# A change to a kernel

A Trainium2 kernel in Tile. Each change is traced through the code before it is run; then its result is given, and at the end why.

## The inputs

From the reference program:

~~~python
D_MODEL = 1024
BATCH = 1
SEQ = 512
DEPTH = 1
ROPE_THETA = 500000.0
NORM_EPS = 1e-6
MLA_HEADS = 8
MLA_NOPE = 64
MLA_ROPE = 32
MLA_V = 64
KV_LORA = 4 * MLA_V
Q_LORA = 3 * KV_LORA
ATTN_Q_BLOCK = 128
MOBA_HEADS = 8
MOBA_HD = 64
MOBA_ROT = MOBA_HD // 4
MOBA_BLOCK = 256
MOBA_TOPK = 3
MOBA_Q_CHUNK = 32
N_GROUPS = 4
EXPERTS_PER_GROUP = 8
N_EXPERTS = N_GROUPS * EXPERTS_PER_GROUP
EXPERT_TOPK = 2
EXPERT_FF = 256
EXPERT_BLOCK = 256
IN_SPLITS = (Q_LORA, KV_LORA, MLA_ROPE,
             MOBA_HEADS * MOBA_HD, MOBA_HEADS * MOBA_HD, MOBA_HEADS * MOBA_HD,
             D_MODEL, D_MODEL)
IN_WIDTH = sum(IN_SPLITS)
kernel_name = 'hybrid_mla_moba_hmoe_block'
_drawn_inputs = setup_inputs
def setup_inputs(seed: int = 0) -> dict:
    key = jax.random.key(seed)
    ks = jax.random.split(key, 20)
    f32 = jnp.float32
    L = DEPTH
    def dense(k, shape, fan_in):
        return jax.random.normal(k, shape, f32) * fan_in ** -0.5
    def gain(k, shape):
        return 1.0 + 0.02 * jax.random.normal(k, shape, f32)
    return {
        'x': jax.random.normal(ks[0], (BATCH, SEQ, D_MODEL), f32),
        'attn_norm': gain(ks[1], (L, D_MODEL)),
        'w_in': dense(ks[2], (L, D_MODEL, IN_WIDTH), D_MODEL),
        'q_norm': gain(ks[3], (L, Q_LORA)),
        'w_uq': dense(ks[4], (L, Q_LORA, MLA_HEADS * (MLA_NOPE + MLA_ROPE)), Q_LORA),
        'kv_norm': gain(ks[5], (L, KV_LORA)),
        'w_ukv': dense(ks[6], (L, KV_LORA, MLA_HEADS * (MLA_NOPE + MLA_V)), KV_LORA),
        'w_o_mla': dense(ks[7], (L, MLA_HEADS * MLA_V, D_MODEL), MLA_HEADS * MLA_V),
        'w_o_moba': dense(ks[8], (L, MOBA_HEADS * MOBA_HD, D_MODEL), MOBA_HEADS * MOBA_HD),
        'w_out': dense(ks[9], (L, D_MODEL, D_MODEL), D_MODEL),
        'ffn_norm': gain(ks[10], (L, D_MODEL)),
        'w_router_group': dense(ks[11], (L, D_MODEL, N_GROUPS), D_MODEL),
        'b_router_group': 0.01 * jax.random.normal(ks[12], (L, N_GROUPS), f32),
        'w_router_expert': dense(ks[13], (L, N_GROUPS, D_MODEL, EXPERTS_PER_GROUP), D_MODEL),
        'b_router_expert': 0.01 * jax.random.normal(ks[14], (L, N_GROUPS, EXPERTS_PER_GROUP), f32),
        'w_exp_gate': dense(ks[15], (L, N_EXPERTS, D_MODEL, EXPERT_FF), D_MODEL),
        'w_exp_up': dense(ks[16], (L, N_EXPERTS, D_MODEL, EXPERT_FF), D_MODEL),
        'w_exp_down': dense(ks[17], (L, N_EXPERTS, EXPERT_FF, D_MODEL), EXPERT_FF),
        'final_norm': gain(ks[18], (D_MODEL,)),
    }
def setup_inputs(seed=0):
    import zlib
    import numpy as np
    out = dict(_drawn_inputs(seed))
    spreads = {}
    factors = {'attn_norm': 4.088,
     'q_norm': 5.575,
     'kv_norm': 8.0,
     'b_router_group': 27.408,
     'b_router_expert': 29.28,
     'final_norm': 8.433,
     'ffn_norm': 8.0}
    for name, (base, spread) in spreads.items():
        noise = np.random.default_rng([zlib.crc32(name.encode()), seed]).standard_normal(out[name].shape)
        drawn = base * np.exp(spread * noise) if base else spread * noise
        out[name] = jnp.asarray(drawn.astype(out[name].dtype))
    for name, factor in factors.items():
        out[name] = (out[name] * factor).astype(out[name].dtype)
    return out
~~~

## The kernel

This version passes the check below. Parts that the changes do not touch are left out, as marked.

~~~python
import math
from contextlib import ExitStack
import numpy as np
import concourse.bass as bass
import concourse.tile as tile
from concourse import mybir
from concourse.masks import make_identity
F32 = mybir.dt.float32
F32R = mybir.dt.float32r
BF16 = mybir.dt.bfloat16
F16 = mybir.dt.float16
I32 = mybir.dt.int32
U32 = mybir.dt.uint32
AF = mybir.ActivationFunctionType
ALU = mybir.AluOpType
AX = mybir.AxisListType
PSUM = bass.MemoryType.PSUM
P = 128
T = 512
NT = T // P
D = 1024
KD = D // P
QL, KVL, KR = 768, 256, 32
CC = QL + KVL + KR
H = 8
EPS = 1e-6
NEG = -1e30
NE = 32
NH = 20
class Layer:
    def __init__(self, ctx, tc, io):
        self.ctx, self.tc, self.nc, self.io = ctx, tc, tc.nc, io
    def evac_split(self, hi, lo, ps):
        nc = self.nc
        nc.scalar.copy(hi, ps)
        return nc.vector.tensor_tensor(lo, ps, hi.bitcast(F32), ALU.subtract)
    def rstd(self, ss, n):
        nc = self.nc
        r = self.small.tile([P, 1], F32, name="rstd", tag="rstd", bufs=4)
        nc.gpsimd.tensor_scalar(r, ss, 1.0 / n, EPS, ALU.mult, ALU.add)
        nc.gpsimd.tensor_tensor(r, r, self.mhalf, ALU.pow)
        return r
    def load_raw(self, src, shape):
        raw = self.wp.tile([P, *shape], F32, name="wraw", tag="wraw")
        self.last_raw = self.nc.sync.dma_start(raw, src)
        return raw
    def split(self, raw, gain=None):
        nc = self.nc
        hi = self.wp.tile(list(raw.shape), F32R, name="whi", tag="whi")
        lo = self.wp.tile(list(raw.shape), F32R, name="wlo", tag="wlo")
# ... lines 51 to 58 left out
        return hi, lo
    def load_split(self, src, shape, gain=None):
        return self.split(self.load_raw(src, shape), gain)
    def half(self, name, dt=F32, shape=(2048,)):
        return self.big.tile([P] + list(shape), dt, name=name, tag="big")
    def ktiles(self, name, dt=F32, n=2):
        hs = [self.half(name, dt, (4, T)) for _ in range(n)]
        return hs
    def proj(self, w, groups, act_hi, act_lo, ncols, evac, gain):
        nc = self.nc
        ps = [self.acc.tile([P, 512], F32, name="pacc", tag="acc") for _ in range(NT)]
# ... lines 70 to 86 left out
    def rope(self, dst, src, cc, ss, nh, half, f):
        nc = self.nc
        r = 2 * half
        t1 = self.rw.tile([P, nh, r], F32, name="rope1", tag="rope1", bufs=1)
        t2 = self.rw.tile([P, nh, r], F32, name="rope2", tag="rope2", bufs=1)
        def mul(o, a, b):
            nc.vector.scalar_tensor_tensor(o, a, f, b.unsqueeze(1).to_broadcast([P, nh, b.shape[1]]),
                                           ALU.mult, ALU.mult)
        mul(t1, src, cc)
        mul(t2[:, :, 0:half], src[:, :, half:r], ss[:, 0:half])
        mul(t2[:, :, half:r], src[:, :, 0:half], ss[:, half:r])
        nc.vector.tensor_tensor(dst, t1, t2, ALU.add)
    def setup(self):
        nc, tc, ctx, io = self.nc, self.tc, self.ctx, self.io
        self.const = ctx.enter_context(tc.tile_pool(name="const", bufs=1, side="left"))
        self.small = ctx.enter_context(tc.tile_pool(name="small", bufs=1, side="left"))
        self.big = ctx.enter_context(tc.tile_pool(name="big", bufs=16, side="left"))
        c = self.const
        self.ident = c.tile([P, P], F32, name="ident")
        make_identity(nc, self.ident)
        self.mhalf = c.tile([P, 1], F32, name="mhalf")
        nc.gpsimd.memset(self.mhalf, -0.5)
    def load_consts(self):
        nc, io, c = self.nc, self.io, self.rw
        self.mask = c.tile([P, T], BF16, name="mask", bufs=1)
        self.after(nc.gpsimd.dma_start(self.mask, io["mask"]), self.started)
        self.rt = c.tile([P, NT, 96], F32, name="ropet", bufs=1)
        self.load_late(self.rt, io["rope"].rearrange("(t p) c -> p t c", p=P))
        self.ccA = [self.rt[:, t, 0:32] for t in range(NT)]
        self.ssA = [self.rt[:, t, 32:64] for t in range(NT)]
        self.ccB = [self.rt[:, t, 64:80] for t in range(NT)]
        self.ssB = [self.rt[:, t, 80:96] for t in range(NT)]
    def normed_T(self):
# ... lines 120 to 127 left out
        warm = self.mp.tile([P, 512], F32, name="ptr", tag="m")
        for i in range(12):
            nc.tensor.transpose(warm[:, 0:P], self.ident, self.ident)
        E = mybir.EngineType
# ... lines 132 to 156 left out
    def norm_factor(self, r, x, junk, n):
        nc = self.nc
        nc.scalar.activation(junk, x, AF.Square, accum_out=r)
        self.norm_power(r, n)
    def norm_power(self, r, n):
        nc = self.nc
        nc.gpsimd.tensor_scalar(r, r, 1.0 / n, EPS, ALU.mult, ALU.add)
        nc.gpsimd.tensor_tensor(r, r, self.mhalf, ALU.pow)
    def transpose_split(self, src, nblk, dst, k0, t):
        nc = self.nc
        g = 0
        while g < nblk:
            n = min(4 - (k0 + g) % 4, nblk - g)
            ps = self.mp.tile([P, 512], F32, name="ptr", tag="m")
# ... lines 171 to 177 left out
    def w_in_view(self, c0, nc_):
        w = self.io["w_in"][0]
        def v(k0, nk):
            return w[k0 * P:(k0 + nk) * P, c0:c0 + nc_].rearrange("(j p) f -> p j f", p=P)
        return v
    def mla_compress(self):
# ... lines 184 to 186 left out
        W = CC // 3
        for ch in range(3):
            c0 = ch * W
            def evac(t, ps, c0=c0):
                n = min(W, D - c0)
                r = self.r[:, 0, t:t + 1]
                nc.scalar.mul(craw[t // 2][:, t % 2, c0:c0 + n], ps[:, :n], r)
                if n < W:
                    self.rope(self.kr[:, t].unsqueeze(1), ps[:, n:W].unsqueeze(1), self.ccA[t], self.ssA[t], 1, 16, r)
# ... lines 196 to 205 left out
        ps = self.mp.tile([P, 512], F32, name="ptr", tag="m")
# ... lines 207 to 210 left out
    def mla_qkv(self):
# ... lines 212 to 216 left out
        for ch in range(2):
            def evac(t, ps, ch=ch):
                pv = ps.rearrange("p (h c) -> p h c", c=128)
                kc = self.rw.tile([P, 4, 96], F32, name="kc", tag="rw")
                r = self.r[:, 2, t:t + 1]
                nc.vector.tensor_scalar(self.V[0][:, t, ch * 256:(ch + 1) * 256].rearrange("p (h c) -> p h c", c=64),
                                        pv[:, :, 64:128], r, None, ALU.mult)
                nc.scalar.mul(kc[:, :, 0:64], pv[:, :, 0:64], r)
                nc.gpsimd.tensor_copy(kc[:, :, 64:96], self.kr[:, t].unsqueeze(1).to_broadcast([P, 4, 32]))
                self.head_T(kc, self.kT[ch], t)
# ... lines 227 to 229 left out
        for ch in range(2):
            def evac(t, ps, ch=ch):
                pv = ps[:, :384].rearrange("p (h c) -> p h c", c=96)
                qr = self.rw.tile([P, 4, 96], F32, name="qr", tag="rw")
                r = self.r[:, 1, t:t + 1]
                nc.scalar.mul(qr[:, :, 0:64], pv[:, :, 0:64], r)
                self.rope(qr[:, :, 64:96], pv[:, :, 64:96], self.ccA[t], self.ssA[t], 4, 16, r)
                self.head_T(qr, self.qT[ch], t)
            self.proj(lambda k0, nk, ch=ch: wq[k0 * P:(k0 + nk) * P, ch * 384:(ch + 1) * 384]
                      .rearrange("(j p) f -> p j f", p=P), (3, 3), *self.cT, 384, evac, self.gc)
    def head_T(self, src, dst, t):
        nc = self.nc
        ps = self.mp.tile([P, 512], F32, name="ptr", tag="m")
        for h in range(4):
            nc.tensor.transpose(ps[0:96, h * P:(h + 1) * P], src[:, h], self.ident)
        nc.vector.tensor_copy(dst[0:96, :, t * P:(t + 1) * P],
                              ps[0:96].rearrange("p (a b) -> p a b", b=P))
    def moba_qkv(self):
# ... lines 248 to 250 left out
        for which in range(2):
            def evac(t, ps, which=which):
                pv = ps.rearrange("p (h c) -> p h c", c=64)
                qr = self.rw.tile([P, 8, 64], F32, name="qrb", tag="rw")
                r = self.r[:, 0, t:t + 1]
                nc.scalar.mul(qr[:, :, 16:64], pv[:, :, 16:64], r)
                self.rope(qr[:, :, 0:16], pv[:, :, 0:16], self.ccB[t], self.ssB[t], 8, 8, r)
                qf = qr.rearrange("p h c -> p (h c)")
                pt = self.mp.tile([P, 512], F32, name="ptr", tag="m")
                for m in range(4):
                    nc.tensor.transpose(pt[:, m * P:(m + 1) * P], qf[:, m * P:(m + 1) * P], self.ident)
                nc.vector.tensor_copy(self.QB[which][:, :, t * P:(t + 1) * P],
                                      pt.rearrange("p (a b) -> p a b", b=P))
            self.proj(self.w_in_view(CC + which * 512, 512), (4, 4), *self.hT, 512, evac, self.gx)
        def evac_v(t, ps):
            nc.scalar.mul(self.V[1][:, t, :], ps, self.r[:, 0, t:t + 1])
        self.proj(self.w_in_view(CC + 1024, 512), (4, 4), *self.hT, 512, evac_v, self.gx)
    def attention(self, br, pairs):
        nc = self.nc
        self.oT[br] = (self.half("oThi", F32R, (4, T)), self.half("oTlo", F32R, (4, T)))
        scale = (96 if br == 0 else 64) ** -0.5
        both = [self.acc.tile([P, 512], F32, name="pacc", tag="acc") for _ in range(2)] if br == 1 else None
        seen = None
        for m in pairs:
            O = self.op.tile([P, T], F32, name="O", tag="o")
            for i in range(NT):
                n = (i + 1) * P
                qs = slice(i * P, n)
                S = both or [self.mp.tile([P, 512], F32, name="S", tag="m") for _ in range(2)]
                for h in range(2):
                    if br == 0:
                        hh = 2 * m + h
                        q = self.qT[hh // 4][0:96, hh % 4, qs]
                        k = self.kT[hh // 4][0:96, hh % 4, 0:n]
                    else:
                        q = self.QB[0][64 * h:64 * h + 64, m, qs]
                        k = self.QB[1][64 * h:64 * h + 64, m, 0:n]
                    mm = nc.tensor.matmul(S[h][:, :n], q, k, start=True, stop=True)
                    if both and seen and h == 0:
                        self.after(mm, seen)
                PT = []
                for h in range(2):
                    E = self.rw.tile([P, T], F32, name="E", tag="E", bufs=4)
                    mx = self.small.tile([P, 1], F32, name="mx", tag="mx", bufs=8)
                    sm = self.small.tile([P, 1], F32, name="sm", tag="sm", bufs=8)
                    seen = nc.vector.tensor_tensor_reduce(out=E[:, :n], in0=S[h][:, :n], in1=self.mask[:, T - n:T],
                                                   scale=-scale, scalar=3e38, op0=ALU.add, op1=ALU.min,
                                                   accum_out=mx)
                    nc.scalar.activation(E[:, :n], E[:, :n], AF.Exp, bias=mx, scale=-1.0, accum_out=sm)
                    nc.vector.reciprocal(sm, sm)
                    nc.vector.tensor_scalar(E[:, :n], E[:, :n], sm, None, ALU.mult)
                    pt = self.mp.tile([P, 512], F32, name="ptr", tag="m")
                    for k in range(i + 1):
                        nc.tensor.transpose(pt[:, k * P:(k + 1) * P], E[:, k * P:(k + 1) * P], self.ident)
                    ptb = self.rw.tile([P, T], F32, name="PT", tag="PT", bufs=3)
                    if h == 0:
                        nc.scalar.copy(ptb[:, :n], pt[:, :n])
                    else:
                        nc.vector.tensor_copy(ptb[:, :n], pt[:, :n])
                    PT.append(ptb)
                for k in range(i + 1):
                    for h in range(2):
# ... lines 313 to 316 left out
    def gate_T(self, c0):
        nc = self.nc
        G = self.ktiles("gate")
        for ch in range(4):
            hi, lo = self.load_split(self.w_in_view(c0 + ch * 256, 256)(0, KD), (KD, 256), self.gx)
            for dd in range(2):
                d = ch * 2 + dd
                ds = slice(dd * P, (dd + 1) * P)
                ps = self.acc.tile([P, 512], F32, name="pacc", tag="acc")
# ... lines 326 to 331 left out
    def mix(self, Ga, Gb):
        nc, io = self.nc, self.io
        HT = T // 2
        self.mT = [[self.half(n, F32R, (KD, HT)) for _ in range(2)] for n in ("mThi", "mTlo")]
        for ch in range(4):
# ... lines 337 to 339 left out
            for dd in range(2):
# ... lines 341 to 343 left out
                for G, W, br in ((Ga, Wa, 0), (Gb, Wb, 1)):
                    g = G[d // 4][:, d % 4]
                    gs.append(g)
                    nc.scalar.activation(g, g, AF.Sigmoid)
                    ps = self.acc.tile([P, 512], F32, name="pacc", tag="acc")
# ... lines 349 to 352 left out
                    nc.vector.tensor_tensor(g, g, ps, ALU.mult)
                nc.vector.tensor_tensor(gs[0], gs[0], gs[1], ALU.add)
                for h in range(2):
                    m, hi, lo = gs[0][:, h * HT:(h + 1) * HT], self.mT[0][h][:, d], self.mT[1][h][:, d]
                    nc.scalar.copy(hi, m)
                    nc.vector.tensor_tensor(lo, m, hi.bitcast(F32), ALU.subtract)
    def attn_out(self):
# ... lines 360 to 365 left out
        def mm(ps, t, k, hi, lo):
            ah, al = (self.mT[i][t // 2][:, k, (t % 2) * P:(t % 2 + 1) * P] for i in range(2))
            nc.tensor.matmul(ps, ah, hi, start=k == 0, stop=False)
            nc.tensor.matmul(ps, ah, lo, start=False, stop=False)
            nc.tensor.matmul(ps, al, hi, start=False, stop=k == KD - 1)
        def add(t, ps, cs):
            nc.vector.tensor_tensor(self.x2[t][:, cs], self.x2[t][:, cs], ps, ALU.add)
        ps = [self.acc.tile([P, 512], F32, name="pacc", tag="acc") for _ in range(NT)]
        for g in range(2):
            hi, lo = self.load_split(w[:, 4 * g:4 * g + 4, 0:512], (4, 512))
            for t in range(NT):
                for k in range(4):
                    mm(ps[t], t, 4 * g + k, hi[:, k], lo[:, k])
                if g == 1:
                    add(t, ps[t], slice(0, 512))
        self.x2T = self.bl.tile([P, D], F32, name="x2T", tag="t4", bufs=1).rearrange("p (h c) -> p h c", h=2)
        ws = [self.load_split(w[:, :, c:c + 256], (KD, 256)) for c in (512, 768)]
        self.junk = self.bl.tile([P, D], F32, name="junk", tag="xg", bufs=1)
        self.hot = self.bl.tile([P, T], F32, name="hot", tag="S", bufs=1).rearrange("p (t s) -> p t s", s=P)
        units = [(p, t) for p in range(2) for t in range(NT)]
        lg = self.op.tile([P, T], F32, name="O", tag="o")
        self.lg = lg[:, 0:160].rearrange("p (t c) -> p t c", c=40)
        self.ix = lg[:, 160:176]
        E = mybir.EngineType
        with self.tc.manual_schedule(engines={E.PE, E.DVE, E.Activation, E.Pool}):
            R = {}
            for u in range(len(units) + 2):
                here = u < len(units)
                cur = R.get(u - 1)
                old = R.pop(u - 2, None)
                if here:
                    p, t = units[u]
                    hi, lo = ws[p]
                    ps = self.acc.tile([P, 512], F32, name="pacc", tag="acc")[:, 0:256]
                    for k in range(0, 3):
                        mm(ps, t, k, hi[:, k], lo[:, k])
                if u == len(units):
                    self.rows_T = [self.acc.tile([P, 512], F32, name="pacc", tag="acc") for _ in range(2)]
                    self.take_rows(0, range(4))
                if u == 2:
                    nc.scalar.activation(self.small.tile([P, 1], F32, name="exp"), self.x2[0][:, 0:1], AF.Exp, scale=0.0)
                if cur:
                    cur.squares()
                    cur.transposes()
                if here:
                    for k in range(3, 6):
                        mm(ps, t, k, hi[:, k], lo[:, k])
                if u == len(units):
                    self.take_rows(0, range(4, 6))
                if old and old.p:
                    old.ranks()
                if u == len(units):
                    self.take_rows(0, range(6, 8))
                if cur:
                    cur.products()
                if cur and cur.p:
                    cur.choose_group()
                if u == len(units):
                    self.take_rows(1, range(8))
                    self.take_rows(2, range(8))
                if u == len(units) + 1:
                    self.take_rows(3, range(8))
                if here:
                    for k in range(6, KD):
                        mm(ps, t, k, hi[:, k], lo[:, k])
                    add(t, ps, slice(512 + 256 * p, 768 + 256 * p))
                    R[u] = Route(self, p, t)
                if old and old.p:
                    old.slots()
                if cur and cur.p:
                    cur.choose_experts()
                if u == len(units):
                    self.rows = self.clean_rows()
                if old and old.p:
                    old.exps()
                if u == len(units) + 1:
                    self.first_rows()
                if old and old.p:
                    old.weights()
            nc.scalar.dma_start(self.Wd.rearrange("(t p) c -> p t c", p=P), self.W)
    def first_rows(self):
        nc = self.nc
        self.xT0 = self.new_xT()
        for g in range(2):
            self.scale_T(self.rows_T[g], self.xT0, g, 2)
        nc.scalar.activation(self.small.tile([P, 1], F32, name="silu"), self.mhalf, AF.Silu)
        self.xf = self.const.tile([P, NE // 2], F32, name="xf")
        self.xi = self.const.tile([P, NE // 2], I32, name="xi")
        nc.vector.tensor_copy(self.xf, self.ix)
        nc.gpsimd.tensor_scalar(self.xi, self.xf, 1024.0, None, ALU.add)
    def take_rows(self, t, blocks):
        for j in blocks:
            self.nc.tensor.matmul(self.rows_T[j // 4][:, j % 4 * P:(j % 4 + 1) * P],
                                  self.x2[t].rearrange("s (p j) -> s j p", j=KD)[:, j], self.hot[:, t],
                                  start=j % 4 == 0 and t == 0, stop=t == NT - 1, skip_group_check=True)
    def take_weights(self):
        nc = self.nc
        ps = self.mp.tile([P, 512], F32, name="ptr", tag="m")[:, 0:NE + 1]
        for t in range(NT):
            nc.tensor.matmul(ps, self.hot[:, t], self.W[:, t], start=t == 0, stop=t == NT - 1)
        return self.slot_weights(0, ps, nc.vector)
    def clean_rows(self):
        rows = self.new_rows()
        for r in rows:
            self.nc.gpsimd.memset(r, 0.0)
        return rows
    def new_rows(self):
        return (self.bl.tile([P, D], F32, name="xg", tag="xg", bufs=1),
                self.bl.tile([P, NE + 1], F32, name="wg", tag="wg", bufs=2))
    def load_late(self, dst, src):
        self.after(self.nc.sync.dma_start(dst, src), self.first_raw)
    def route_setup(self):
        nc, tc, io, c = self.nc, self.tc, self.io, self.const
        self.dram = dp = self.ctx.enter_context(tc.tile_pool(name="dram", bufs=1, space=bass.MemoryType.DRAM))
        self.x2d = dp.tile([T, D], F32, name="x2d")
        self.Wd = dp.tile([T, NE + 1], F32, name="Wd")
        self.wr = c.tile([P, KD, 40], F32, name="wr")
        nc.gpsimd.memset(self.wr, 0.0)
        self.load_late(self.wr[:, :, 0:4], io["w_router_group"][0].rearrange("(j p) g -> p j g", p=P))
        for g in range(4):
            self.load_late(self.wr[:, :, 8 + 8 * g:16 + 8 * g],
                              io["w_router_expert"][0, g].rearrange("(j p) e -> p j e", p=P))
        self.gpj = c.tile([P, KD], F32, name="gpj")
        self.load_late(self.gpj, io["ffn_norm"][0].rearrange("(p j) -> p j", p=P))
        gcol = c.tile([P, KD], F32, name="gcol")
        self.load_late(gcol, io["ffn_norm"][0].rearrange("(j p) -> p j", p=P))
        nc.vector.tensor_scalar(self.gpj, self.gpj, 32.0, None, ALU.mult)
        nc.vector.tensor_scalar(gcol, gcol, 32.0, None, ALU.mult)
        nc.vector.tensor_tensor(self.wr, self.wr, gcol.unsqueeze(2).to_broadcast([P, KD, 40]), ALU.mult)
        self.rb = c.tile([P, 40], F32, name="rb")
        nc.gpsimd.memset(self.rb, -3e38)
        self.load_late(self.rb[:, 0:4], io["b_router_group"][0:1, :].to_broadcast([P, 4]))
        self.load_late(self.rb[:, 8:40], io["b_router_expert"].rearrange("o g e -> o (g e)")
                          .to_broadcast([P, 32]))
        self.rc = c.tile([P, 33 + NT], F32, name="rc")
        self.load_late(self.rc, io["rconst"])
        self.iota32 = self.rc[:, 0:32]
        self.slot = self.rc[:, 32:33]
        self.token = self.rc[:, 33:33 + NT]
        self.tri = c.tile([P, 2, P], F16, name="tri")
        self.after(nc.gpsimd.dma_start(self.tri, io["tri"]), self.started)
        self.tm = c.tile([P, T], F16, name="tm")
        self.after(nc.gpsimd.dma_start(self.tm, io["tm"]), self.started)
        self.M = c.tile([P, NT, NE], F16, name="M")
        self.sq = c.tile([P, 2, NT], F32, name="sq")
        self.W = c.tile([P, NT, NE + 1], F32, name="W")
        self.iotaU = c.tile([P, NE], U32, name="iotaU")
        nc.vector.tensor_copy(self.iotaU, self.iota32)
    def new_w(self):
        i = self.nw % NH
        self.nw += 1
        if i == 0:
            return self.bl.tile([P, 2048], F32, name="w", tag="w", bufs=1)
        pool, tag = {11: (self.wp, "wraw"), 12: (self.wp, "wraw"), 13: (self.wp, "whi"), 14: (self.wp, "wlo"),
                     19: (self.wp, "wlo")}.get(i, (self.big, "big"))
        return pool.tile([P, 2048], F32, name="w", tag=tag)
    def load(self, dst, src):
        d = self.nc.sync.dma_start(dst, src)
        if len(self.loads) >= 2:
            self.after(d, self.loads[-2])
        self.loads.append(d)
    def load_w(self, src, how):
        w = self.new_w()
        self.load(w, src.rearrange(how, p=P))
        return w
    def after(self, inst, earlier):
        self.tc.add_manual_dep(_ins(inst), _ins(earlier).name,
                               mybir.DependencyInfo(mybir.DependencyClass.Sync, mybir.DependencyReason.DATA),
                               reason="loads in flight")
    def load_gu(self, q):
        io = self.io
        ws = [[self.load_w(io[n][0, 2 * q + e], "(p j) f -> p (j f)") for e in range(2)]
              for n in ("w_exp_gate", "w_exp_up")]
        return list(zip(*ws))
    def load_d(self, q):
        if q == NE // 2 - 1:
            ws = [self.new_w() for _ in range(2)]
            for h in range(2):
                hs = slice(h * 512, h * 512 + 512)
                for e in range(2):
                    src = self.io["w_exp_down"][0, 2 * q + e].rearrange("(p j) d -> p j d", p=P)
                    self.load(ws[e].rearrange("p (j d) -> p j d", j=2)[:, :, hs], src[:, :, hs])
            return ws
        return [self.load_w(self.io["w_exp_down"][0, 2 * q + e], "(p j) d -> p (j d)") for e in range(2)]
    def row_index(self):
        return self.small.tile([P, 1], I32, name="xi", tag="xi", bufs=4)
    def gather_rows(self, xi, rows=None):
        nc = self.nc
        xg, wg = rows or self.new_rows()
        for dst, src in ((xg, self.x2d), (wg, self.Wd)):
            nc.gpsimd.indirect_dma_start(out=dst, out_offset=None, in_=src,
                                         in_offset=bass.IndirectOffsetOnAxis(ap=xi, axis=0),
                                         bounds_check=T - 1, oob_is_err=False)
        return xg, wg
    def slot_weights(self, q, wg, eng):
        sw = self.small.tile([P, 2], F32, name="sw", tag="sw", bufs=3)
        for e in range(2):
            es = slice(64 * e, 64 * e + 64)
            eng.tensor_copy(sw[es, 0:1], wg[es, 2 * q + e:2 * q + e + 1])
        eng.tensor_copy(sw[:, 1:2], wg[:, NE:NE + 1])
        return sw[:, 0:1], sw[:, 1:2]
    def gathered_T(self, xg, xT, g):
        nc = self.nc
        ps = self.mp.tile([P, 512], F32, name="ptr", tag="m")
        for j in range(4):
            nc.tensor.transpose(ps[:, j * P:(j + 1) * P], xg.rearrange("s (p j) -> s j p", j=KD)[:, g * 4 + j], self.ident)
        self.scale_T(ps, xT, g, 2 * (1 - g))
    def scale_T(self, ps, xT, g, n):
        nc = self.nc
        gains = self.gpj[:, g * 4:g * 4 + 4]
        for j in range(n):
            nc.scalar.mul(xT[:, g * 4 + j], ps[:, j * P:(j + 1) * P], gains[:, j:j + 1])
        nc.vector.tensor_tensor(xT[:, g * 4 + n:g * 4 + 4], ps[:, n * P:].rearrange("p (a b) -> p a b", b=P),
                                gains[:, n:4].unsqueeze(2).to_broadcast([P, 4 - n, P]), ALU.mult)
    def new_xT(self):
        return self.bl.tile([P, D], F32, name="xT", tag="t4", bufs=1).rearrange("p (a b) -> p a b", b=P)
    def gate_up(self, gu, xT, r, between):
        nc = self.nc
        GU = [self.gp.tile([P, T], F32, name=n, tag=n) for n in ("G", "U")]
        a = self.bl.tile([P, 256], F32, name="a", tag="a", bufs=1)
        ap = a.rearrange("s (j p) -> s p j", p=P)
        for i in range(2):
            for j in range(KD):
                for e in range(2):
                    es = slice(64 * e, 64 * e + 64)
                    nc.tensor.matmul(GU[i][es, 0:256], xT[:, j, es], gu[e][i][:, j * 256:(j + 1) * 256],
                                     start=j == 0, stop=j == KD - 1)
                between(i * KD + j)
# ... lines 594 to 598 left out
    def act_T(self, a, ps):
        nc = self.nc
        for j in range(2):
            nc.tensor.transpose(ps[:, j * P:(j + 1) * P], a[:, j * P:(j + 1) * P], self.ident)
        aT = a.rearrange("p (a b) -> p a b", b=P)
        nc.scalar.copy(aT, ps.rearrange("p (a b) -> p a b", b=P))
        return aT
    def down(self, wd, aT, sw, half):
        return self.down_split(self.down_products(wd, aT, half), sw, half)
    def down_products(self, wd, aT, half):
        nc = self.nc
        yp = self.yp.tile([P, 512], F32, name="yp", tag="y")
        for j in range(2):
            for e in range(2):
                es = slice(64 * e, 64 * e + 64)
                nc.tensor.matmul(yp[es], aT[:, j, es], wd[e][:, j * D + half * 512:j * D + half * 512 + 512],
                                 start=j == 0, stop=j == 1)
        return yp
    def down_split(self, yp, sw, half):
        nc = self.nc
        yh, yl = (self.yhl[:, (2 * half + i) * 512:(2 * half + i + 1) * 512] for i in range(2))
        nc.scalar.mul(yh, yp, sw)
        nc.vector.scalar_tensor_tensor(yl, yp, sw, yh.bitcast(F32), ALU.mult, ALU.subtract)
        return yh, yl
    def one_hot(self, xf):
        S = self.bl.tile([P, T], F32R, name="S", tag="S", bufs=1)
        self.nc.vector.tensor_scalar(S, self.tm, xf, None, ALU.is_equal)
        return S
    def combine(self, S, y, half, t):
        nc = self.nc
        hs = slice(half * 512, half * 512 + 512)
        cp = self.cp.tile([P, 512], F32, name="cp", tag="c")
        nc.tensor.matmul(cp, S[:, t * P:(t + 1) * P], y[0], start=True, stop=False)
        nc.tensor.matmul(cp, S[:, t * P:(t + 1) * P], y[1], start=False, stop=True)
        nc.vector.tensor_tensor(self.x2[t][:, hs], self.x2[t][:, hs], cp, ALU.add)
    def experts(self):
        nc, tc = self.nc, self.tc
        NP = NE // 2
        wgu, wd = {}, {}
        for q in range(3):
            wgu[q], wd[q] = self.load_gu(q), self.load_d(q)
        self.yhl = self.wp.tile([P, 2048], F32R, name="yhl", tag="whi")
        with tc.manual_schedule(engines={mybir.EngineType.PE}):
            xT, sw = {0: self.xT0}, {}
            xg = {1: self.gather_rows(self.xi[:, 1:2], self.rows)}
            S, y, todo = None, None, []
            for q in range(NP):
                if q > 0 and q + 2 < NP:
                    wgu[q + 2], wd[q + 2] = self.load_gu(q + 2), self.load_d(q + 2)
                    if q + 2 == NP - 1:
                        self.load_final()
                if q:
                    sw[q] = self.slot_weights(q, wg, nc.gpsimd)
                def some(n):
                    for _ in range(min(n, len(todo))):
                        self.combine(S, y[todo[0][0]], *todo[0])
                        todo.pop(0)
                def between(j):
                    if q == 0 and j == 4:
                        sw[0] = self.take_weights()
                    if q == 0 and j == 9:
                        self.count_blocks()
                    if j % 2 and 3 <= j <= 13:
                        some(1)
                a = self.gate_up(wgu.pop(q), xT.pop(q), lambda: sw[q][1], between)
                if q + 1 < NP:
                    xT[q + 1] = self.new_xT()
                    x, wg = xg.pop(q + 1)
                    for g in range(2):
                        self.gathered_T(x, xT[q + 1], g)
                if q + 2 < NP:
                    xg[q + 2] = self.gather_rows(self.xi[:, q + 2:q + 3])
                aT = self.act_T(*a)
                some(8)
                S = self.one_hot(self.xf[:, q:q + 1])
# ... lines 674 to 676 left out
                if q == NP - 1:
                    self.last(S, dn, aT, sw[q][0])
                    break
                for h in range(2):
                    y[h] = self.down(dn, aT, sw[q][0], h)
    def last(self, S, dn, aT, sw):
        E = mybir.EngineType
        self.out = [self.big.tile([P, 2, D], F32, name="fin", tag="big") for _ in range(2)]
        with self.tc.manual_schedule(engines={E.DVE, E.Activation}):
            yp = [self.down_products(dn, aT, h) for h in range(2)]
            y = [self.down_split(yp[0], sw, 0), None]
            self.combine(S, y[0], 0, 0)
            y[1] = self.down_split(yp[1], sw, 1)
            for t in range(NT):
                if t + 1 < NT:
# ... lines 692 to 698 left out
    def load_final(self):
        nc = self.nc
        self.fin = self.big.tile([P, 2, D], F32, name="fin", tag="big")
        nc.sync.dma_start(self.fin[:, 0], self.io["final_norm"].unsqueeze(0).to_broadcast([P, D]))
    def final_squares(self, t):
        ss = self.small.tile([P, 1], F32, name="ss", tag="ss", bufs=4)
        self.nc.scalar.activation(self.fin[:, 1], self.x2[t], AF.Square, accum_out=ss)
        self.rf[t] = self.rstd(ss, D)
    def final_scale(self, t):
        o = self.out[t // 2][:, t % 2]
        self.nc.vector.scalar_tensor_tensor(o, self.x2[t], self.rf[t], self.fin[:, 0], ALU.mult, ALU.mult)
        self.nc.sync.dma_start(self.io["out"][0, t * P:(t + 1) * P, :], o)
    def count_blocks(self):
        nc, c = self.nc, self.const
        ps = self.mp.tile([P, 512], F32, name="ptr", tag="m")
        for u in range(NT):
            nc.tensor.matmul(ps[0:1, 0:NE], self.tri[:, 1, 0:1], self.M[:, u], start=u == 0, stop=u == NT - 1)
        most, nb, ge = (c.tile([1, n], F32, name=m) for m, n in (("most", 1), ("nb", 1), ("ge", NE)))
        nc.vector.tensor_reduce(most, ps[0:1, 0:NE], AX.X, ALU.max)
        nc.vector.scalar_tensor_tensor(ge, self.iota32[0:1], 64.0, most.to_broadcast([1, NE]), ALU.mult, ALU.is_lt,
                                       accum_out=nb)
        self.nblk = c.tile([1, 1], I32, name="nblk")
        nc.vector.tensor_copy(self.nblk, nb)
    def overflow(self):
        nc, tc, io, c = self.nc, self.tc, self.io, self.const
        n = nc.values_load(self.nblk, min_val=0, max_val=T // 64, skip_runtime_bounds_check_because="at most 512 tokens")
        with tc.If(n > 1):
            ov = [self.half("ov", F32, (2048,)) for _ in range(6)]
            zb = self.half("zb", F16, (T,))
            st = self.half("st", F32, (2,))
            slot, ecol = st[:, 0:1], st[:, 1:2]
            zd = self.dram.tile([NE, T], F16, name="Zd")
            zs = self.half("zs", F16, (T,))[0:NE]
            zp = self.mp.tile([P, 512], F32, name="ptr", tag="m")[0:NE]
            for t in range(NT):
# ... lines 734 to 737 left out
            nc.sync.dma_start(zd, zs)
            nc.gpsimd.tensor_copy(slot, self.slot)
            with tc.For_i(1, n):
                nc.gpsimd.tensor_scalar(slot, slot, 64.0, None, ALU.add)
                for e in range(2):
                    nc.gpsimd.memset(ecol[64 * e:64 * e + 64], float(e))
                with tc.For_i(0, NE, 2) as e0:
                    self.overflow_pair(e0, ov, zb, slot, ecol, zd)
# ... lines 746 to 748 left out
    def overflow_pair(self, e0, ov, zb, slot, ecol, zd):
        nc, io = self.nc, self.io
        rows = self.new_rows()
        for r in rows:
            nc.gpsimd.memset(r, 0.0)
        for e in range(2):
            es = slice(64 * e, 64 * e + 64)
            for i, n in enumerate(("w_exp_gate", "w_exp_up", "w_exp_down")):
                nc.sync.dma_start(ov[3 * e + i], io[n][0, bass.ds(e0 + e, 1)].rearrange("o (p j) f -> p (o j f)", p=P))
            nc.sync.dma_start(zb[es], zd[bass.ds(e0 + e, 1)].to_broadcast([64, T]))
        xf = self.small.tile([P, 1], F32, name="xf", tag="xf", bufs=6)
        hit = self.mp.tile([P, 512], F32, name="ptr", tag="m")
        nc.vector.scalar_tensor_tensor(hit, zb, slot, self.tm, ALU.is_equal, ALU.mult, accum_out=xf)
        xi = self.row_index()
        nc.gpsimd.tensor_scalar(xi, xf, 1024.0, None, ALU.add)
        xg, wg = self.gather_rows(xi, rows)
        sw = self.small.tile([P, 1], F32, name="sw", tag="sw", bufs=3)
        nc.vector.scalar_tensor_tensor(hit[:, 0:NE], self.iota32, ecol, wg[:, 0:NE], ALU.is_equal, ALU.mult, accum_out=sw)
        nc.gpsimd.tensor_scalar(ecol, ecol, 2.0, None, ALU.add)
        xT = self.new_xT()
        for g in range(2):
            self.gathered_T(xg, xT, g)
        aT = self.act_T(*self.gate_up([(ov[3 * e], ov[3 * e + 1]) for e in range(2)], xT, lambda: wg[:, NE:NE + 1], lambda j: None))
        S = self.one_hot(xf)
        for h in range(2):
            y = self.down([ov[2], ov[5]], aT, sw, h)
            for t in range(NT):
                self.combine(S, y, h, t)
    def run(self):
# ... lines 778 to 780 left out
        PS = dict(space=PSUM, reuse_waits="tile")
        SB = dict(reuse_waits="tile")
        self.wp = ctx.enter_context(tc.tile_pool(name="wp", bufs=2, side="right", **SB))
        with ExitStack() as a:
            self.acc = a.enter_context(tc.tile_pool(name="acc", bufs=4, **PS))
            self.mp = a.enter_context(tc.tile_pool(name="mp", bufs=3, **PS))
            self.op = a.enter_context(tc.tile_pool(name="op", bufs=1, **PS))
            with tc.tile_pool(name="rw", bufs=2, side="left", **SB) as self.rw:
# ... lines 789 to 796 left out
            self.bl = ctx.enter_context(tc.tile_pool(name="bl", bufs=3, side="left", **SB))
# ... lines 798 to 801 left out
        self.gp = ctx.enter_context(tc.tile_pool(name="gp", bufs=1, **PS))
        self.yp = ctx.enter_context(tc.tile_pool(name="yp", bufs=2, **PS))
        self.cp = ctx.enter_context(tc.tile_pool(name="cp", bufs=2, **PS))
        self.mp = ctx.enter_context(tc.tile_pool(name="mp2", bufs=2, **PS))
        self.experts()
        self.overflow()
def _ins(x):
    return getattr(x, "ins", x)
class Route:
    def __init__(self, L, p, t):
        self.L, self.nc, self.p, self.t = L, L.nc, p, t
        self.x2 = L.x2[t]
        self.cols = ((0, 768), (768, D))[p]
        self.ts = slice(t * P, (t + 1) * P)
    def tmp(self, name, shape, dt=F32):
        return self.L.small.tile([P] + shape, dt, name=name, tag=name, bufs=3)
    def squares(self):
        nc, L = self.nc, self.L
        c0, c1 = self.cols
        ss = L.sq[:, self.p, self.t:self.t + 1]
        nc.scalar.activation(L.junk[:, c0:c1], self.x2[:, c0:c1], AF.Square, accum_out=ss)
        nc.scalar.dma_start(L.x2d[self.ts, c0:c1], self.x2[:, c0:c1])
        if self.p == 0:
            nc.gpsimd.tensor_scalar(ss, ss, EPS * D, None, ALU.add)
    def transposes(self):
        nc, L = self.nc, self.L
        self.xT = []
        c0, c1 = self.cols
        for a in range(c0, c1, 512):
            n = min(512, c1 - a)
            ps = L.mp.tile([P, 512], F32, name="ptr", tag="m")
            for j in range(n // P):
                nc.tensor.transpose(ps[:, j * P:(j + 1) * P], self.x2[:, a + j * P:a + (j + 1) * P], L.ident)
            xT = L.x2T[:, (a // 512 + self.p) % 2, 0:n]
            nc.scalar.copy(xT, ps[:, 0:n])
            self.xT += [(a // P + j, xT[:, j * P:(j + 1) * P]) for j in range(n // P)]
    def products(self):
        L = self.L
        self.lg = L.lg[:, self.t]
        for j, xT in self.xT:
            self.nc.tensor.matmul(self.lg, xT, L.wr[:, j], start=j == 0 and self.t == 0, stop=j == KD - 1,
                                  skip_group_check=True)
    def choose_group(self):
        nc, L, t = self.nc, self.L, self.t
        self.W = L.W[:, t]
        self.r = self.W[:, NE:NE + 1]
        nc.gpsimd.tensor_tensor(self.r, L.sq[:, 1, t:t + 1], L.sq[:, 0, t:t + 1], ALU.add)
        nc.gpsimd.tensor_tensor(self.r, self.r, L.mhalf, ALU.pow)
        self.lv = self.tmp("lv", [40])
        nc.vector.scalar_tensor_tensor(self.lv, self.lg, self.r, L.rb, ALU.mult, ALU.add)
        self.g8, gi = self.tmp("g8", [8]), self.tmp("gi", [8], U32)
        nc.vector.max(self.g8, self.lv[:, 0:8])
        nc.vector.max_index(gi, self.g8, self.lv[:, 0:8])
        mk = self.tmp("mk", [4])
        nc.vector.tensor_tensor(mk, L.iotaU[:, 0:4], gi[:, 0:1].to_broadcast([P, 4]), ALU.not_equal)
        self.es = self.tmp("es", [32])
        nc.vector.scalar_tensor_tensor(self.es.rearrange("p (g e) -> p g e", g=4),
                                       mk.unsqueeze(2).to_broadcast([P, 4, 8]), NEG,
                                       self.lv[:, 8:40].rearrange("p (g e) -> p g e", g=4), ALU.mult, ALU.add)
    def choose_experts(self):
        nc, L = self.nc, self.L
        self.v8, vi = self.tmp("v8", [8]), self.tmp("vi", [8], U32)
        nc.vector.max(self.v8, self.es)
        nc.vector.max_index(vi, self.v8, self.es)
        self.Mk = self.tmp("Mk", [2, NE])
        nc.vector.tensor_tensor(self.Mk, L.iotaU.unsqueeze(1).to_broadcast([P, 2, NE]),
                                vi[:, 0:2].unsqueeze(2).to_broadcast([P, 2, NE]), ALU.is_equal)
        nc.vector.tensor_tensor(L.M[:, self.t], self.Mk[:, 0], self.Mk[:, 1], ALU.add)
        self.AB = self.tmp("AB", [2, 96], F16)
        nc.scalar.mul(self.AB[:, :, 64:96], self.Mk, L.token[:, self.t:self.t + 1])
        self.f = self.tmp("f", [8])
        nc.gpsimd.tensor_scalar(self.f[:, 0:1], self.g8[:, 0:1], -1.0, None, ALU.mult)
        nc.gpsimd.tensor_scalar(self.f[:, 1:2], self.v8[:, 0:1], -1.0, None, ALU.mult)
    def ranks(self):
        nc, L, t = self.nc, self.L, self.t
        N = L.mp.tile([P, 512], F32, name="ptr", tag="m")[:, 0:NE]
        for u in range(t + 1):
            nc.tensor.matmul(N, L.tri[:, int(u < t)], L.M[:, u], start=u == 0, stop=u == t)
        slots = L.tm[:, 0:64].unsqueeze(1).to_broadcast([P, 2, 64])
        def at(out, n):
            nc.vector.scalar_tensor_tensor(out, slots, 2049.0, n.unsqueeze(2).to_broadcast([P, 2, 64]),
                                           ALU.add, ALU.is_equal)
        at(L.hot[:, t].rearrange("p (e s) -> p e s", e=2), N[:, 0:2])
        n = self.tmp("n", [2])
        for c in range(2):
            nc.vector.scalar_tensor_tensor(self.es, self.Mk[:, c], 1.0, N, ALU.mult, ALU.mult, accum_out=n[:, c:c + 1])
        at(self.AB[:, :, 0:64], n)
    def slots(self):
        nc, L, t = self.nc, self.L, self.t
        for e in range(2):
            for c in range(2):
                nc.tensor.matmul(L.ix[64 * e:64 * e + 64], self.AB[:, c, 0:64],
                                 self.AB[:, c, 64:96].rearrange("p (q e) -> p e q", e=2)[:, e],
                                 start=False, stop=t == NT - 1 and c == 1, skip_group_check=True)
    def exps(self):
        nc, f = self.nc, self.f
        nc.scalar.activation(f[:, 3:4], self.v8[:, 1:2], AF.Exp, bias=f[:, 1:2], scale=1.0)
        nc.scalar.activation(self.tmp("eg", [4]), self.lv[:, 0:4], AF.Exp, bias=f[:, 0:1], scale=1.0,
                             accum_out=f[:, 2:3])
    def weights(self):
        nc, f = self.nc, self.f
        sg, e2, den = (f[:, i:i + 1] for i in range(2, 5))
        w = f[:, 6:8]
        nc.vector.scalar_tensor_tensor(den, e2, 1.0, sg, ALU.add, ALU.mult)
        nc.vector.reciprocal(w[:, 0:1], den)
        nc.vector.tensor_tensor(w[:, 1:2], w[:, 0:1], e2, ALU.mult)
        W = self.W[:, 0:NE]
        nc.vector.tensor_scalar(W, self.Mk[:, 0], w[:, 0:1], None, ALU.mult)
        nc.vector.scalar_tensor_tensor(W, self.Mk[:, 1], w[:, 1:2], W, ALU.mult, ALU.add)
def shape_consts():
    out = {}
    def tab(half):
        e = (-np.arange(half, dtype=np.float32) / np.float32(half)).astype(np.float32)
        inv = np.power(np.float32(500000.0), e).astype(np.float32)
        ang = np.arange(T, dtype=np.float32)[:, None] * inv[None, :]
        c, s = np.cos(ang).astype(np.float32), np.sin(ang).astype(np.float32)
        return [c, c, -s, s]
# ... lines 919 to 930 left out
    out["rconst"] = rc
    out["tm"] = np.broadcast_to(np.arange(T, dtype=np.float32) - 1024, (P, T)).copy()
    return out
INS = ("x", "attn_norm", "w_in", "q_norm", "w_uq", "kv_norm", "w_ukv", "w_o_mla", "w_o_moba", "w_out",
       "ffn_norm", "w_router_group", "b_router_group", "w_router_expert", "b_router_expert",
       "w_exp_gate", "w_exp_up", "w_exp_down", "final_norm")
def body(tc, io):
    with ExitStack() as ctx:
        L = Layer(ctx, tc, io)
        L.setup()
        L.run()
def kernel(**inputs):
# ... lines 943 to 945 left out
    data = {n: inputs[n] for n in INS}
    data.update(shape_consts())
    arrays, io = {}, {}
    for n, a in data.items():
        arrays[f"in_{n}_dram"] = a = np.ascontiguousarray(a)
        io[n] = nc.dram_tensor(f"in_{n}_dram", a.shape, mybir.dt.from_np(a.dtype), kind="ExternalInput").ap()
    io["out"] = nc.dram_tensor("out_0_dram", (1, T, D), F32, kind="ExternalOutput").ap()
# ... lines 953 to 957 left out
~~~

## The check

Each version is built for the chip and then run in the instruction-level simulator with its race detector on. The run must end, and the outputs must be finite and agree with the reference within bounds. A version can fail by a data race, a semaphore race, a deadlock, NaN or inf, wrong values, a read of memory that it has not written, or a refusal by the build. The simulator fills memory that was never written with NaN and refuses most reads of bytes that still belong to an earlier tile. Tile gives a tile its slot at its first write; tiles of one tag take their slots in the order in which the code first writes them, while other ready work may be reordered; a deadlock over slots is found when the kernel is built. The race detector takes semaphore waits and drains, with what follows from them, as order. Queue order serves between TensorE's matmuls and transposes, except in the row-tile case below; on another engine it does not order a compute instruction's write after an earlier compute instruction's read, whatever the distance. It also counts as data races, when nothing orders them, two engines on one PSUM bank and 32-partition quadrant, reads included; two matmuls from different row tiles of one tiling mode into one bank and quadrant; and two Pool instructions in which different Q7 cores both read or both write the same 16 partitions, the cores being counted from each operand's start partition. A wait on an engine's compute instruction covers its earlier compute instructions. Most reads of SBUF or PSUM bytes last written under another tensor's name are refused, padding included.

## Change 1, to the kernel above

~~~diff
--- before.py
+++ after.py
@@ -388,7 +388,7 @@
         self.ix = lg[:, 160:176]
         E = mybir.EngineType
         with self.tc.manual_schedule(engines={E.PE, E.DVE, E.Activation, E.Pool}):
-            R = {}
+            R, last = {}, []
             for u in range(len(units) + 2):
                 here = u < len(units)
                 cur = R.get(u - 1)
@@ -407,6 +407,8 @@
                 if cur:
                     cur.squares()
                     cur.transposes()
+                if old and old.p:
+                    old.exps()
                 if here:
                     for k in range(3, 6):
                         mm(ps, t, k, hi[:, k], lo[:, k])
@@ -424,24 +426,25 @@
                     self.take_rows(1, range(8))
                     self.take_rows(2, range(8))
                 if u == len(units) + 1:
+                    for t in range(NT - 1):
+                        last[t].slots()
                     self.take_rows(3, range(8))
                 if here:
                     for k in range(6, KD):
                         mm(ps, t, k, hi[:, k], lo[:, k])
                     add(t, ps, slice(512 + 256 * p, 768 + 256 * p))
                     R[u] = Route(self, p, t)
-                if old and old.p:
-                    old.slots()
                 if cur and cur.p:
                     cur.choose_experts()
+                    last.append(cur)
                 if u == len(units):
                     self.rows = self.clean_rows()
-                if old and old.p:
-                    old.exps()
                 if u == len(units) + 1:
                     self.first_rows()
                 if old and old.p:
+                    old.places()
                     old.weights()
+            self.last_slots = last[-1].slots
             nc.scalar.dma_start(self.Wd.rearrange("(t p) c -> p t c", p=P), self.W)
     def first_rows(self):
         nc = self.nc
@@ -451,8 +454,11 @@
         nc.scalar.activation(self.small.tile([P, 1], F32, name="silu"), self.mhalf, AF.Silu)
         self.xf = self.const.tile([P, NE // 2], F32, name="xf")
         self.xi = self.const.tile([P, NE // 2], I32, name="xi")
+    def tokens(self):
+        nc = self.nc
+        self.last_slots()
         nc.vector.tensor_copy(self.xf, self.ix)
-        nc.gpsimd.tensor_scalar(self.xi, self.xf, 1024.0, None, ALU.add)
+        nc.vector.tensor_scalar(self.xi, self.xf, 1024.0, None, ALU.add)
     def take_rows(self, t, blocks):
         for j in blocks:
             self.nc.tensor.matmul(self.rows_T[j // 4][:, j % 4 * P:(j % 4 + 1) * P],
@@ -639,8 +645,7 @@
             wgu[q], wd[q] = self.load_gu(q), self.load_d(q)
         self.yhl = self.wp.tile([P, 2048], F32R, name="yhl", tag="whi")
         with tc.manual_schedule(engines={mybir.EngineType.PE}):
-            xT, sw = {0: self.xT0}, {}
-            xg = {1: self.gather_rows(self.xi[:, 1:2], self.rows)}
+            xT, sw, xg = {0: self.xT0}, {}, {}
             S, y, todo = None, None, []
             for q in range(NP):
                 if q > 0 and q + 2 < NP:
@@ -654,6 +659,9 @@
                         self.combine(S, y[todo[0][0]], *todo[0])
                         todo.pop(0)
                 def between(j):
+                    if q == 0 and j == 2:
+                        self.tokens()
+                        xg[1] = self.gather_rows(self.xi[:, 1:2], self.rows)
                     if q == 0 and j == 4:
                         sw[0] = self.take_weights()
                     if q == 0 and j == 9:
@@ -814,7 +822,7 @@
         self.cols = ((0, 768), (768, D))[p]
         self.ts = slice(t * P, (t + 1) * P)
     def tmp(self, name, shape, dt=F32):
-        return self.L.small.tile([P] + shape, dt, name=name, tag=name, bufs=3)
+        return self.L.small.tile([P] + shape, dt, name=name, tag=name, bufs=4 if name == "AB" else 2)
     def squares(self):
         nc, L = self.nc, self.L
         c0, c1 = self.cols
@@ -867,8 +875,6 @@
         nc.vector.tensor_tensor(self.Mk, L.iotaU.unsqueeze(1).to_broadcast([P, 2, NE]),
                                 vi[:, 0:2].unsqueeze(2).to_broadcast([P, 2, NE]), ALU.is_equal)
         nc.vector.tensor_tensor(L.M[:, self.t], self.Mk[:, 0], self.Mk[:, 1], ALU.add)
-        self.AB = self.tmp("AB", [2, 96], F16)
-        nc.scalar.mul(self.AB[:, :, 64:96], self.Mk, L.token[:, self.t:self.t + 1])
         self.f = self.tmp("f", [8])
         nc.gpsimd.tensor_scalar(self.f[:, 0:1], self.g8[:, 0:1], -1.0, None, ALU.mult)
         nc.gpsimd.tensor_scalar(self.f[:, 1:2], self.v8[:, 0:1], -1.0, None, ALU.mult)
@@ -877,15 +883,18 @@
         N = L.mp.tile([P, 512], F32, name="ptr", tag="m")[:, 0:NE]
         for u in range(t + 1):
             nc.tensor.matmul(N, L.tri[:, int(u < t)], L.M[:, u], start=u == 0, stop=u == t)
-        slots = L.tm[:, 0:64].unsqueeze(1).to_broadcast([P, 2, 64])
-        def at(out, n):
-            nc.vector.scalar_tensor_tensor(out, slots, 2049.0, n.unsqueeze(2).to_broadcast([P, 2, 64]),
-                                           ALU.add, ALU.is_equal)
-        at(L.hot[:, t].rearrange("p (e s) -> p e s", e=2), N[:, 0:2])
+        self.at(L.hot[:, t].rearrange("p (e s) -> p e s", e=2), N[:, 0:2])
+        self.N = N
+    def at(self, out, n):
+        slots = self.L.tm[:, 0:64].unsqueeze(1).to_broadcast([P, 2, 64])
+        self.nc.vector.scalar_tensor_tensor(out, slots, 2049.0, n.unsqueeze(2).to_broadcast([P, 2, 64]),
+                                            ALU.add, ALU.is_equal)
+    def places(self):
+        nc, L, t, N = self.nc, self.L, self.t, self.N
         n = self.tmp("n", [2])
         for c in range(2):
             nc.vector.scalar_tensor_tensor(self.es, self.Mk[:, c], 1.0, N, ALU.mult, ALU.mult, accum_out=n[:, c:c + 1])
-        at(self.AB[:, :, 0:64], n)
+        self.at(self.AB[:, :, 0:64], n)
     def slots(self):
         nc, L, t = self.nc, self.L, self.t
         for e in range(2):
@@ -895,6 +904,8 @@
                                  start=False, stop=t == NT - 1 and c == 1, skip_group_check=True)
     def exps(self):
         nc, f = self.nc, self.f
+        self.AB = self.tmp("AB", [2, 96], F16)
+        nc.scalar.mul(self.AB[:, :, 64:96], self.Mk, self.L.token[:, self.t:self.t + 1])
         nc.scalar.activation(f[:, 3:4], self.v8[:, 1:2], AF.Exp, bias=f[:, 1:2], scale=1.0)
         nc.scalar.activation(self.tmp("eg", [4]), self.lv[:, 0:4], AF.Exp, bias=f[:, 0:1], scale=1.0,
                              accum_out=f[:, 2:3])
~~~

### Trace

1. Hunks in order.
- `attn_out`: adds list `last`. `old.exps()` moves up to just after `cur.transposes()`. `slots()` of t=0..2 moves to u=9, before `take_rows(3, ...)`. `places()` runs before `weights()`. `self.last_slots` keeps t=3's `slots`.
- `first_rows` loses the `xf`/`xi` writes. `tokens()` gets them plus `last_slots()`, and `xi` moves from Pool to DVE.
- `experts`: the first gather and `tokens()` move into `between(2)` of q=0.
- `tmp`: bufs 3 becomes 2, with 4 for "AB".
- `choose_experts` loses the `AB` write, which goes to `exps`. `ranks` splits into `ranks` and `places`, and N (tag "m") is kept in `self.N`.

2. Indices of `last`. Units 4..7 have p=1 and t=0..3. `cur` is unit 4 at u=5 and unit 7 at u=8, so `last` has four entries by the end of u=8. At u=9 `last[0..2]` exist. Their `places()` ran at u=6, 7 and 8, so AB columns 0:64 are written before PE reads them. The loop reuses the name `t`, but at u=9 `here` is false and no later line of that trip reads it.

3. Do two slots suffice for the temporaries? At u=7, `old` is unit 5 and `cur` is unit 6. `choose_group` of unit 6 writes `lv`, `g8`, `gi`, `mk` and `es`. The previous holder of `es` two tiles back is unit 4, last used in `places()` at u=6. `Mk` and `f` of unit 4 end in `weights()` at u=6; `v8` and `lv` of unit 4 end in `exps()` at u=6. Two live tiles fit two slots at the first, middle and last trips.

4. AB has four tiles for four units and no fifth, so holding t=3's until `tokens()` blocks nobody. Its columns 64:96 come from `nc.scalar.mul(self.AB[:, :, 64:96], self.Mk, ...)`. `Mk` was written one trip earlier. Columns 0:64 come from `self.at(self.AB[:, :, 0:64], n)`. `small` shrinks elsewhere, so no space sum is needed.

5. Does `N` starve "m", with 3 slots? At u=7 one transpose tile is taken and then N. `places()` reads N at the end of the trip, and the next tile is the u=8 transpose. At most two are live. DVE alone reads N, after the PE group ends.

6. Do the manual orders cycle in `attn_out`? At u=9 ACT runs `exps`, needing `f` (Pool, u=8) and `v8` (DVE, u=8). PE runs `ranks`, then slots 0..2, then `take_rows(3)`, which waits for `hot[3]` from `ranks` on DVE. DVE then runs `first_rows`, `places` and `weights`. Every arrow points forward.

7. Accumulation bits for `ix`. The bank is cleared by the `start` of `products` at j=0, t=0, over all four quadrants. `slots` uses `start=False` on columns 160:176, whose bits are clear, so its first write overwrites and later ones add; the Trainium skill's PSUM page gives that rule. Delaying t=3 leaves the sum intact, provided no other tile starts a group in that bank first.

8. `tokens()` operands: `nc.vector.tensor_copy(self.xf, self.ix)` reads fp32 PSUM, which is legal on DVE. `xi` is an int32 SBUF write of an fp32 sum of small integers, so it is exact. `xf` and `xi` are const tiles made in `first_rows` and first written in `tokens()`, before the gather reads `xi[:, 1:2]`. `xg[1]` is filled at j=2 and popped after `gate_up`. `rows` were cleared at u=8, and the gather follows by tracked tiles.

9. Which tile is `ix`? `lg = self.op.tile([P, T], F32, name="O", tag="o")`. `self.op` is entered in `a`, with 4 acc, 3 mp and 1 op bank: all eight. `gp` (G and U), `yp` 2, `cp` 2 and `mp2` 2 are opened after that block, again all eight. `attn_out` needs `acc` and `op`, so it belongs inside `a`; its call is in left-out lines. Before, the last access to `lg` was in `first_rows`, inside the block. Now `last_slots()` writes it and DVE reads it from `experts()`, after `a` has closed.

10. Does new data overwrite it by address? Placed in opening order, `op` holds bank 7; G and U take 0 and 1, and `mp2` takes 6 and 7. Before j=2 of q=0 only G has been written in `gate_up`. `take_weights` takes an `mp2` tile at j=4 and `count_blocks` at j=9, both later on PE. So on that layout the values survive to the copy, and the later writer only needs a wait on the copy. The printed lines do not fix this layout.

11. What does the late access do to the release? A tile's release depends on all its accessors, so `lg` is not released until the `tokens()` copy. That copy waits for `last_slots()` on PE. `with tc.manual_schedule(engines={mybir.EngineType.PE})` puts those matmuls after the G matmuls of j=0..2. If G's allocation needs the closed stack's pools released, PE holds G waiting for `lg`, and `lg` waits for a PE instruction behind G: a cycle found at build. If reuse is judged tile by tile, as `reuse_waits="tile"` may mean, G waits only for the old `acc` tile and there is no cycle. The printed lines do not settle which.

12. Other outcomes of the same access: a builder check on a tile of a closed pool, or a wait fixed at the close that misses the DVE read and lets a later `mp2` matmul race it. Both are less supported than the release edge of step 11.

13. Weighing. Temporaries, AB, N, accumulation bits and index values all close. The one open place is `self.last_slots()` and the copy of `self.ix`, on a tile whose pool has closed while the eight banks of `a` are handed to new pools. Tile-grained reuse would let it through; otherwise the fixed PE order most likely gives a slot deadlock at build. The forecast leans to that deadlock, with a pass close behind.

Verdict before the run: it deadlocks (chance of passing: 40 in 100).

### Result

The version passed the check.

## Why change 1 passed

A near version read memory that it had not written, or went out of bounds:

~~~text
RuntimeError: Attempt to read data for sbuf tensor AB_4257 (id: 532) accessed memory that's uninitialized
~~~

From that version to this one:

~~~diff
--- before.py
+++ after.py
@@ -426,7 +426,7 @@
                     self.take_rows(1, range(8))
                     self.take_rows(2, range(8))
+                if u == len(units) + 1:
                     for t in range(NT - 1):
                         last[t].slots()
-                if u == len(units) + 1:
                     self.take_rows(3, range(8))
                 if here:
~~~

The place that breaks most easily is the PE read of `AB` in `slots()`. Its stationary operand `self.AB[:, c, 0:64]` is written only by `places()`, at the end of a trip, while `exps()` writes only columns 64:96.

At u=8 `last` already holds units 4, 5 and 6. The near version called `last[t].slots()` for all three under `if u == len(units):`. Unit 6 was `old` in that trip: its `exps()` had been issued, but its `places()` stood below the call. Its columns 0:64 were therefore unwritten, which fits "sbuf tensor AB_4257 ... uninitialized". The message does not give the token index, but units 4 and 5 had run `places()` at u=6 and u=7, so t=2 is the only candidate.

Moving `if u == len(units) + 1:` above the loop puts the calls at u=9, after `places()` of u=8. Unit 7 runs `places()` at u=9 and is read through `self.last_slots()` in `tokens()`, later still. The deciding rule, that a matmul operand's bytes need a writer earlier in the code, comes from the check as the message reports it. The four `AB` slots keep every tile alive until its read. In the passing kernel before the change, `slots()` in the same trip followed `ranks()`, which wrote columns 0:64.

The trace in hindsight. Step 2 visited the deciding place and closed it correctly: "AB columns 0:64 are written before PE reads them" holds because `places()` ran at u=6, 7 and 8.

Step 13 went wrong. Step 11 made a build deadlock depend on "If G's allocation needs the closed stack's pools released" and left that open; step 13 turned the condition into the forecast. No printed line makes a new tile wait for a whole closed pool. Both `PS` and `SB` carry `reuse_waits="tile"`, and `G` needs one bank, not all eight. On step 10's own layout, with G in bank 0 and `op` in bank 7, the G matmuls of j=0..2 do not wait for `lg`, so no cycle follows. That layout is still likely rather than shown.

The build and simulator accepted this use of `self.ix`, so neither the cycle nor the refusal and race named in step 12 occurred there; a chip was not run. The remaining counts, two slots for the temporaries and at most two live "m" tiles, hold.

To carry over. When a method is split so that one part of a tile is written earlier and the rest at the end of a pipelined trip, check for each moved reader that both writers precede it for the newest unit. When the new pool has `reuse_waits="tile"`, base a deadlock over a late PSUM read on the bank that the new tile takes, not on the old pool being closed.
